# Transformer trunk layer: gated mLSTM, pooling branch, squared-ReLU feed-forward with seven-product blocks

A Trainium2 kernel in Tile, and a series of changes to it. Each change is traced through the code, then its result is given.

The kernel takes 1,024 tokens in two halves of 512: projections, causal convolution, a pooled branch and a chunked mLSTM feed `out_proj`, layer norm, a squared-ReLU feed-forward and a second layer norm. Every large product is three matmuls over `F32R` high and low parts, which ScalarE and VectorE make, mostly in `split`. A software clock interleaves the work in trace order: `later` queues a stage, and `tick` runs what is due between matmul groups. Many activations live in `bigp` until `early.close()`, after which `fq` takes over that memory for feed-forward weights and hidden blocks; `wp` holds split operands, and `mm`, `ml` and `tr` are the PSUM tags. Tile tracks each tile's accesses, inserts the semaphore waits, and gives a slot to a new tile only after all accessors of the old one.

## The inputs

The reference program's inputs, by name, type and shape:

~~~text
x: float32 [1, 1024, 1024]
w_in: float32 [1, 1024, 2568]
b_gate: float32 [1, 8]
w_conv: float32 [1, 4, 1024]
hn_g: float32 [1, 512]
w_pool: float32 [1, 4, 128, 128]
pool_scale: float32 [1, 512]
w_out: float32 [1, 1024, 1024]
ln1_g: float32 [1, 1024]
ln1_b: float32 [1, 1024]
w_ff1: float32 [1, 1024, 4096]
w_ff2: float32 [1, 4096, 1024]
ln2_g: float32 [1, 1024]
ln2_b: float32 [1, 1024]
~~~

## The kernel

This version passes the check below.

~~~python
import math
from contextlib import ExitStack
import concourse.bass as bass
import concourse.tile as tile
from concourse import mybir
from concourse._compat import with_exitstack
from concourse.masks import make_identity
F32 = mybir.dt.float32
F32R = mybir.dt.float32r
I32 = mybir.dt.int32
AF = mybir.ActivationFunctionType
ALU = mybir.AluOpType
P = 128
ALPHA = 2.0 ** 0.25
EPS = 1e-5
NEG = -1.0e30
@with_exitstack
def trunk_layer(ctx: ExitStack, tc: tile.TileContext, x, w_in, b_gate, w_conv, hn_g,
                w_pool, pool_scale, w_out, ln1_g, ln1_b, w_ff1, w_ff2, ln2_g, ln2_b, out):
    nc = tc.nc
    pe, act, dve, pool, sp = nc.tensor, nc.scalar, nc.vector, nc.gpsimd, nc.sync
    x, out = x[0], out[0]
    w_in, b_gate, w_conv, hn_g = w_in[0], b_gate[0:1], w_conv[0], hn_g[0:1]
    w_pool, pool_scale, w_out = w_pool[0], pool_scale[0], w_out[0]
    w_ff1, w_ff2 = w_ff1[0], w_ff2[0]
    S, D = x.shape
    DFF = w_ff1.shape[1]
    KB = D // P
    NH = 4
    HT = 512
    TT = HT // P
    OQ, OK, OV, OO, OP = 0, 512, 1024, 1544, 2056
    const = ctx.enter_context(tc.tile_pool(name="const", bufs=1))
    wp = ctx.enter_context(tc.tile_pool(name="wp", bufs=14))
    rawp = ctx.enter_context(tc.tile_pool(name="rawp", bufs=6))
    zp = ctx.enter_context(tc.tile_pool(name="zp", bufs=8))
    small = ctx.enter_context(tc.tile_pool(name="small", bufs=2))
    ps_mm = ctx.enter_context(tc.tile_pool(name="ps_mm", bufs=4, space=bass.MemoryType.PSUM))
    ps_ml = ctx.enter_context(tc.tile_pool(name="ps_ml", bufs=2, space=bass.MemoryType.PSUM))
    ps_tr = ctx.enter_context(tc.tile_pool(name="ps_tr", bufs=2, space=bass.MemoryType.PSUM))
    dram = ctx.enter_context(tc.tile_pool(name="dram", bufs=2, space=bass.MemoryType.DRAM))
    early = ExitStack()
    bigp = early.enter_context(tc.tile_pool(name="bigp", bufs=39))
    gsp = early.enter_context(tc.tile_pool(name="gsp", bufs=1))
    cnt = [0]
    anchor = [None]
    def nm(s):
        cnt[0] += 1
        return f"{s}_{cnt[0]}"
    def big(shape, dt=F32, name="b"):
        return bigp.tile(shape, dt, tag="big", name=nm(name))
    def sml(shape, tag, bufs=2):
        return small.tile(shape, F32, tag=tag, name=nm(tag), bufs=bufs)
    def mmps(shape):
        return ps_mm.tile(shape, F32, tag="mm", name=nm("mm"))
    def mlps(shape):
        return ps_ml.tile(shape, F32, tag="ml", name=nm("ml"))
    def trps(shape):
        return ps_tr.tile(shape, F32, tag="tr", name=nm("tr"))
    def split(hi, lo, src):
        act.copy(hi, src)
        dve.tensor_tensor(lo, src, hi.bitcast(F32), ALU.subtract)
    def after(ins, anchor, wait=False):
        tc.add_manual_dep(
            ins.ins, anchor.ins.name,
            mybir.DependencyInfo(mybir.DependencyClass.Sync if wait else mybir.DependencyClass.NoSync, mybir.DependencyReason.DATA),
            reason="start of the load")
    def wpiece(src, n, before=None):
        raw = rawp.tile([P, 2, n], F32, tag="raw", name=nm("raw"))
        sp.dma_start(raw, src)
        if before is not None:
            before()
        hi = wp.tile([P, 2, n], F32R, tag="w", name=nm("whi"))
        lo = wp.tile([P, 2, n], F32R, tag="w", name=nm("wlo"))
        split(hi, lo, raw)
        return hi, lo
    def wcols(w, c0, n, lo=0, hi=KB // 2, split_after=None):
        ps = []
        for i in range(lo, hi):
            src = w[2 * i * P:2 * (i + 1) * P, c0:c0 + n].rearrange("(two p) c -> p two c", p=P)
            ps.append(wpiece(src, n, split_after))
        return ps
    def mm3(ps, lh, ll, rh, rl, start, stop, grow=False):
        pe.matmul(ps, lhsT=lh, rhs=rh, start=start, stop=False, skip_group_check=grow)
        pe.matmul(ps, lhsT=lh, rhs=rl, start=False, stop=False, skip_group_check=grow)
        return pe.matmul(ps, lhsT=ll, rhs=rh, start=False, stop=stop, skip_group_check=grow)
    clock = [0]
    tasks = []
    def later(lag, fn):
        tasks.append((clock[0] + lag, len(tasks), fn))
    def tick(n=1):
        for _ in range(n):
            clock[0] += 1
            while True:
                due = [t for t in tasks if t is not None and t[0] <= clock[0]]
                if not due:
                    break
                t = min(due)
                tasks[t[1]] = None
                t[2]()
    ident = const.tile([P, P], F32, name="ident")
    make_identity(nc, ident)
    ones = const.tile([1, P], F32, name="ones")
    pool.memset(ones, 1.0)
    zcol = const.tile([16, 1], F32, name="zcol")
    pool.memset(zcol, 0.0)
    tri = const.tile([P, P], F32, name="tri")
    pool.memset(tri, 1.0)
    pool.affine_select(out=tri, in_=tri, pattern=[[1, P]], compare_op=ALU.is_ge, fill=0.0,
                       base=0, channel_multiplier=-1)
    mask = const.tile([P, P], F32, name="mask")
    pool.memset(mask, 0.0)
    pool.affine_select(out=mask, in_=mask, pattern=[[1, P]], compare_op=ALU.is_ge, fill=NEG,
                       base=0, channel_multiplier=-1)
    rcnt = const.tile([P, 16], F32, name="rcnt")
    for t in range(16):
        pool.memset(rcnt[:, t:t + 1], 1.0 / (t + 1))
    xraw = {}
    def load_x(jp, hc, parts=1):
        raw = rawp.tile([P, 2, 512], F32, tag="raw", name=nm("xraw"))
        n = 2 // parts
        for i in range(0, 2, n):
            sp.dma_start(raw[:, i:i + n, :], x[(2 * jp + i) * P:(2 * jp + i + n) * P, hc * 512:(hc + 1) * 512]
                         .rearrange("(two p) c -> p two c", p=P))
        xraw[jp, hc] = raw
    xT = {}
    def xT_alloc(hf):
        for kb in range(KB):
            if hf == 0:
                t = zp.tile([P, 2, HT], F32R, tag="z", name=nm("xT"))
            elif kb < 3:
                t = wp.tile([P, 2, HT], F32R, tag="w", name=nm("xT"))
            elif kb < 4:
                t = rawp.tile([P, 2, HT], F32R, tag="raw", name=nm("xT"))
            else:
                xT[hf, kb] = (big([P, HT], F32R, "xTh"), big([P, HT], F32R, "xTl"))
                continue
            xT[hf, kb] = (t[:, 0, :], t[:, 1, :])
    def x_transpose(hf, j, hc):
        raw = xraw[hf * 2 + j, hc]
        for kp in range(2 * hc, 2 * hc + 2):
            ps = trps([P, 2, 2, P])
            for b in range(2):
                for a in range(2):
                    kc = (2 * kp + a) % 4
                    pe.transpose(ps[:, a, b, :], raw[:, b, kc * P:(kc + 1) * P], ident)
            for a in range(2):
                hi, lo = xT[hf, 2 * kp + a]
                split(hi[:, 2 * j * P:(2 * j + 2) * P], lo[:, 2 * j * P:(2 * j + 2) * P],
                      ps[:, a].rearrange("p b t -> p (b t)"))
    xT_alloc(0)
    load_x(0, 0, 2)
    load_x(0, 1)
    with tc.manual_schedule(engines={mybir.EngineType.Activation, mybir.EngineType.DVE}):
        w_first = wcols(w_in, OO, 512, 0, 1, split_after=lambda: x_transpose(0, 0, 0))
        w_first += wcols(w_in, OO, 512, 1, 2, split_after=lambda: x_transpose(0, 0, 1))
    w_first += wcols(w_in, OO, 512, 2, 4)
    epsc = const.tile([P, 1], F32, name="epsc")
    pool.memset(epsc, EPS)
    bg = const.tile([P, 8], F32, name="bg")
    hng = big([P, 512], name="hng")
    prow = big([36, P], name="prow")
    pcol = const.tile([P, 36], F32, name="pcol")
    wpl = big([P, 4, P], name="wpl")
    wph, wpll = big([P, 4, P], F32R, "wph"), big([P, 4, P], F32R, "wpll")
    def load_small():
        for t, src in ((hng, hn_g.to_broadcast([P, 512])),
                       (prow[0:32, :], w_conv.rearrange("j (b p) -> (j b) p", p=P)),
                       (prow[32:36, :], pool_scale.rearrange("(b p) -> b p", p=P)),
                       (wpl, w_pool.rearrange("g c d -> c g d")),
                       (bg, b_gate.to_broadcast([P, 8]))):
            after(pool.dma_start(t, src), anchor[0])
    def small_parameters():
        ps = trps([P, 36])
        pe.transpose(ps, prow, ident[:36, :36])
        dve.tensor_copy(pcol, ps)
        split(wph, wpll, wpl)
    qkc = const.tile([P, 8, 3], F32, name="qkc")
    pc = const.tile([P, 4, 15], F32, name="pc")
    pool.memset(qkc, 0.0)
    pool.memset(pc, 0.0)
    mst = const.tile([1, 4], F32, name="mst")
    pool.memset(mst, 0.0)
    og, v1, qT, kT, gt, yTp, yTm = {}, {}, {}, {}, {}, {}, {}
    def o_evac(c, ps):
        if c < TT:
            og[c] = big([P, 512], name="og")
        else:
            if c % 2 == 0:
                og["pair"] = zp.tile([P, 2, 512], F32, tag="z", name=nm("og"))
            og[c] = og["pair"][:, c % 2, :]
        src = ps
        if c >= TT:
            act.copy(og[c], ps)
            src = og[c]
        def gate():
            act.activation(og[c], src, AF.Sigmoid)
            pool.tensor_tensor(og[c], og[c], hng, ALU.mult)
        if c < TT:
            gate()
        else:
            later(6, gate)
    def proj_o(hf):
        w = w_first if hf == 0 else wcols(w_in, OO, 512)
        for jp in range(TT // 2):
            js = (2 * jp, 2 * jp + 1)
            if hf == 0 and jp == 1:
                for hc in range(2):
                    load_x(1, hc)
                    x_transpose(0, 1, hc)
            pss = [mmps([P, 512]) for _ in js]
            for kb in range(KB):
                wh, wl = w[kb // 2]
                for j, ps in zip(js, pss):
                    s = slice(j * P, (j + 1) * P)
                    anchor[0] = mm3(ps, xT[hf, kb][0][:, s], xT[hf, kb][1][:, s],
                                    wh[:, kb % 2, :], wl[:, kb % 2, :], kb == 0, kb == KB - 1)
                if hf == 0 and jp == 0 and kb == 0:
                    load_small()
                if kb == 3:
                    tick()
            for j, ps in zip(js, pss):
                o_evac(hf * TT + j, ps)
            tick()
    def proj_vg(hf):
        w = wcols(w_in, OV, 520)
        gt[hf] = sml([P, TT, 8], "gt")
        for j in range(TT):
            c = hf * TT + j
            s = slice(j * P, (j + 1) * P)
            v1[c] = big([P, 4, 129], name="v1")
            pool.memset(v1[c][:, :, 128:129], 1.0)
            parts = ((0, 256), (256, 264))
            pss = [mmps([P, 264]) for _ in parts]
            for kb in range(KB):
                wh, wl = w[kb // 2]
                for ps, (c0, n) in zip(pss, parts):
                    mm3(ps[:, :n], xT[hf, kb][0][:, s], xT[hf, kb][1][:, s],
                        wh[:, kb % 2, c0:c0 + n], wl[:, kb % 2, c0:c0 + n], kb == 0, kb == KB - 1)
            for part, ps in enumerate(pss):
                act.copy(v1[c][:, 2 * part:2 * part + 2, 0:128],
                         ps[:, 0:256].rearrange("p (h d) -> p h d", d=P))
            dve.tensor_tensor(gt[hf][:, j, :], pss[1][:, 256:264], bg, ALU.add)
            tick()
    def chan_mm(hf, w, cbs):
        pss = [mmps([P, HT]) for _ in cbs]
        for kb in range(KB):
            wh, wl = w[kb // 2]
            for cb, ps in zip(cbs, pss):
                s = slice(cb * P, (cb + 1) * P)
                anchor[0] = mm3(ps, wh[:, kb % 2, s], wl[:, kb % 2, s], xT[hf, kb][0], xT[hf, kb][1],
                                kb == 0, kb == KB - 1)
            if kb == 3:
                tick()
        return pss
    def proj_qk(hf, which, w=None):
        w = w or wcols(w_in, (OQ, OK)[which], 512)
        dst = (qT, kT)[which]
        for j in range(TT):
            c = hf * TT + j
            if hf == 0:
                dst[c] = big([P, 4, P], name="qk")
            else:
                if which == 1:
                    qT["pair", c] = zp.tile([P, 2, 4, P], F32, tag="z", name=nm("qk"))
                dst[c] = qT["pair", c][:, which]
        for cp in (0, 2):
            for cb, ps in zip((cp, cp + 1), chan_mm(hf, w, (cp, cp + 1))):
                b = 4 * which + cb
                u = big([P, HT + 3], name="u")
                dve.tensor_copy(u[:, 0:3], qkc[:, b, :])
                act.copy(u[:, 3:], ps)
                if hf == 0:
                    dve.tensor_copy(qkc[:, b, :], u[:, HT:HT + 3])
                a = big([P, HT], name="cv")
                dve.tensor_scalar(a, u[:, 0:HT], pcol[:, b:b + 1], None, op0=ALU.mult)
                for j in range(1, 4):
                    dve.scalar_tensor_tensor(a, u[:, j:j + HT], pcol[:, 8 * j + b:8 * j + b + 1], a,
                                             op0=ALU.mult, op1=ALU.add)
                for j in range(TT):
                    act.activation(dst[hf * TT + j][:, cb, :], a[:, j * P:(j + 1) * P], AF.Silu)
            tick()
        return w
    def pool_mean(hf, g, ps):
        win = 2 << g
        u = big([P, HT + 15], name="pu")
        pool.tensor_copy(u[:, 0:15], pc[:, g, :])
        act.copy(u[:, 15:], ps)
        if hf == 0:
            pool.tensor_copy(pc[:, g, :], u[:, HT:HT + 15])
        sa = big([P, HT + 15], name="ps")
        dve.tensor_tensor(sa[:, 1:], u[:, 1:], u[:, :HT + 14], ALU.add)
        step = 2
        while step < win:
            sb = big([P, HT + 15], name="ps")
            lo = 2 * step - 1
            dve.tensor_tensor(sb[:, lo:], sa[:, lo:], sa[:, lo - step:HT + 15 - step], ALU.add)
            sa = sb
            step *= 2
        if hf == 0:
            tmp = sml([P, 16], "ptmp", 1)
            pool.tensor_tensor(tmp[:, :win], sa[:, 15:15 + win], rcnt[:, :win], ALU.mult)
            pool.tensor_tensor(tmp[:, :win], tmp[:, :win], u[:, 15:15 + win], ALU.subtract)
        d = sa[:, 15:]
        dve.scalar_tensor_tensor(d, d, 1.0 / win, u[:, 15:], op0=ALU.mult, op1=ALU.subtract)
        if hf == 0:
            pool.tensor_copy(d[:, :win], tmp[:, :win])
        dh, dl = big([P, HT], F32R, "dh"), big([P, HT], F32R, "dl")
        dve.tensor_copy(dh, d)
        dve.tensor_tensor(dl, d, dh.bitcast(F32), ALU.subtract)
        return dh, dl
    def pool_map(hf, g, dh, dl):
        yp = mlps([P, HT])
        mm3(yp, wph[:, g, :], wpll[:, g, :], dh, dl, True, True)
        sc = pcol[:, 32 + g:33 + g]
        yh, yl = big([P, HT], F32R, "yph"), big([P, HT], F32R, "ypl")
        act.activation(yh, yp, AF.Copy, scale=sc)
        dve.scalar_tensor_tensor(yl, yp, sc, yh.bitcast(F32), op0=ALU.mult, op1=ALU.subtract)
        yTp[hf, g] = (yh, yl)
    def proj_p(hf):
        w = wcols(w_in, OP, 512)
        for gp in (0, 2):
            for g, ps in zip((gp, gp + 1), chan_mm(hf, w, (gp, gp + 1))):
                d = pool_mean(hf, g, ps)
                later(4, lambda g=g, d=d: pool_map(hf, g, *d))
            tick()
    G = {}
    def gates_stages(hf):
        g8 = gt[hf]
        iv, fv = g8[:, :, 0:4], g8[:, :, 4:8]
        v3 = lambda t: t.rearrange("p (c h) -> p c h", h=4)
        af, u, lnu, t1 = (sml([P, 16], n, 1) for n in ("g_af", "g_u", "g_ln", "g_t1"))
        lf = sml([P, 16], "g_lf", 1)
        ab = sml([P, 2, 16], "g_ab")
        dve.scalar_tensor_tensor(v3(af), fv, -1.0, fv, op0=ALU.mult, op1=ALU.min)
        act.activation(af, af, AF.Exp)
        dve.tensor_scalar(u, af, 1.0, None, op0=ALU.add)
        act.activation(lnu, u, AF.Ln)
        dve.scalar_tensor_tensor(t1, u, -1.0, af, op0=ALU.add, op1=ALU.subtract)
        dve.reciprocal(u, u)
        dve.tensor_tensor(t1, t1, u, ALU.mult)
        dve.tensor_tensor(t1, lnu, t1, ALU.subtract)
        dve.scalar_tensor_tensor(v3(lf), fv, 0.0, v3(t1), op0=ALU.min, op1=ALU.subtract)
        yield
        pa = trps([P, 16])
        pe.matmul(pa, lhsT=tri, rhs=lf, start=True, stop=True)
        dve.tensor_copy(ab[:, 0, :], pa)
        dve.tensor_tensor(v3(ab[:, 1, :]), iv, v3(ab[:, 0, :]), ALU.subtract)
        yield
        pt = trps([16, 2, P])
        for i in range(2):
            pe.transpose(pt[:, i, :], ab[:, i, :], ident)
        abT = big([16, 2, P], name="g_abT")
        dve.tensor_copy(abT, pt)
        cm = big([16, P], name="g_cm")
        dve.tensor_tensor_scan(cm, zcol.to_broadcast([16, P]), abT[:, 1, :], -3.0e38, op0=ALU.add, op1=ALU.max)
        yield
        pr = trps([1, 2, 16])
        pe.transpose(pr[:, 0, :], abT[:, 0, P - 1:P], ident[:16, :16])
        pe.transpose(pr[:, 1, :], cm[:, P - 1:P], ident[:16, :16])
        row = sml([1, 2, 16], "g_row", 1)
        dve.tensor_copy(row, pr)
        dve.tensor_tensor(row[:, 1, :], row[:, 1, :], row[:, 0, :], ALU.add)
        m = sml([1, 20], "g_m", 1)
        gm = sml([1, 16], "g_gm", 1)
        dve.tensor_copy(m[:, 0:4], mst)
        for c in range(TT):
            s, s2 = slice(4 * c, 4 * c + 4), slice(4 * c + 4, 4 * c + 8)
            dve.tensor_tensor(gm[:, s], row[:, 0, s], m[:, s], ALU.add)
            dve.tensor_tensor(m[:, s2], gm[:, s], row[:, 1, s], ALU.max)
        dve.tensor_copy(mst, m[:, 16:20])
        rr = sml([1, 2, 16], "g_rr", 1)
        dve.tensor_tensor(rr[:, 0, :], row[:, 0, :], m[:, 4:20], ALU.subtract)
        dve.tensor_tensor(rr[:, 1, :], gm, m[:, 4:20], ALU.subtract)
        yield
        pb = trps([P, 2, 16])
        pe.matmul(pb.rearrange("p a b -> p (a b)"), lhsT=ones, rhs=rr.rearrange("p a b -> p (a b)"),
                  start=True, stop=True)
        so, ep = sml([P, 16], "g_so"), sml([P, 16], "g_ep")
        act.activation(so, pb[:, 1, :], AF.Exp)
        dve.tensor_tensor(ep, ab[:, 1, :], pb[:, 0, :], ALU.add)
        act.activation(ep, ep, AF.Exp)
        pm = trps([16, 1])
        pe.transpose(pm, m[:, 0:16], ident[:1, :1])
        mp = sml([16, 1], "g_mp", 1)
        dve.tensor_copy(mp, pm)
        gs = big([16, 2, P], name="g_gs")
        dve.tensor_scalar(gs[:, 0, :], cm, mp, -1.0, op0=ALU.max, op1=ALU.mult)
        act.activation(gs[:, 1, :], gs[:, 0, :], AF.Exp, bias=mp)
        th = big([16, P], name="g_th")
        dve.scalar_tensor_tensor(th, gs[:, 0, :], 0.5 * math.log(P), abT[:, 0, :],
                                 op0=ALU.add, op1=ALU.subtract)
        act.activation(th, th, AF.Exp)
        yield
        pth = trps([P, 16])
        pe.transpose(pth, th, ident[:16, :16])
        thr = sml([P, 16], "g_thr")
        dve.tensor_copy(thr, pth)
        dr = dram.tile([2, 16, P], F32, tag="bounce", name=nm("bounce"))
        act.dma_start(dr.rearrange("a r t -> r a t"), gs)
        G[hf] = dict(so=so, ep=ep, b=ab, thr=thr, dr=dr)
    def gates(hf):
        st = gates_stages(hf)
        for lag in (0, 2, 3, 5, 6, 8):
            later(lag, lambda: next(st, None))
    def rsqrt_eps(v, n):
        w, y, t = (sml([P, n], f"r{n}_{i}") for i in "wyt")
        dve.tensor_scalar(w, v, EPS, None, op0=ALU.add)
        dve.tensor_scalar(y.bitcast(I32), w.bitcast(I32), 1, None, op0=ALU.logical_shift_right)
        dve.tensor_scalar(y.bitcast(I32), y.bitcast(I32), -1, 0x5F3759DF, op0=ALU.mult, op1=ALU.add)
        dve.tensor_scalar(w, w, -0.5, None, op0=ALU.mult)
        for _ in range(3):
            if n == 1:
                dve.scalar_tensor_tensor(t, y, y, w, op0=ALU.mult, op1=ALU.mult)
            else:
                dve.tensor_tensor(t, y, y, ALU.mult)
                dve.tensor_tensor(t, t, w, ALU.mult)
            dve.scalar_tensor_tensor(y, t, 1.5, y, op0=ALU.add, op1=ALU.mult)
        return y
    C = big([P, 4, 129], name="C")
    def mlstm_stages(c):
        hf, j = divmod(c, TT)
        g = G[hf]
        last = c == S // P - 1
        ng = big([P, 4, P], name="ng")
        si = big([P, 4, P], name="si") if c else None
        for i, t in ((0, ng), (1, si))[:2 if c else 1]:
            src = g["dr"][i, 4 * j:4 * j + 4, :]
            sp.dma_start(t.rearrange("p h t -> p (h t)"),
                         src.rearrange("h t -> (h t)").unsqueeze(0).to_broadcast([P, 512]))
        pool.tensor_tensor(ng, ng, mask.unsqueeze(1).to_broadcast([P, 4, P]), ALU.add)
        for h in range(4):
            act.activation(ng[:, h, :], ng[:, h, :], AF.Exp, bias=g["b"][:, 1, 4 * j + h:4 * j + h + 1])
        yield
        q, k, v = qT[c], kT[c], v1[c]
        ps = mlps([P, 4, P])
        for h in range(4):
            pe.matmul(ps[:, h, :], lhsT=k[:, h, :], rhs=q[:, h, :], start=True, stop=True)
        dve.tensor_tensor(ng, ng, ps, ALU.mult)
        if c:
            pool.tensor_tensor(si, si, q, ALU.mult)
        if not last:
            pk = trps([P, 4, P])
            for h in range(4):
                pe.transpose(pk[:, h, :], k[:, h, :], ident)
            kt = big([P, 4, P], name="kt")
            act.copy(kt, pk)
            vs = big([P, 4, 129], name="vs")
            pool.tensor_tensor(vs, v, g["ep"][:, 4 * j:4 * j + 4].unsqueeze(2).to_broadcast([P, 4, 129]),
                               ALU.mult)
        yield
        o = big([P, 4, 129], name="o")
        for hp in range(2):
            po = mlps([P, 2, 129])
            for i in range(2):
                h = 2 * hp + i
                if c:
                    pe.matmul(po[:, i, :], lhsT=si[:, h, :], rhs=C[:, h, :], start=True, stop=False)
                pe.matmul(po[:, i, :], lhsT=ng[:, h, :], rhs=v[:, h, :], start=(c == 0), stop=True)
            act.copy(o[:, 2 * hp:2 * hp + 2, :], po)
        if not last:
            for hp in range(2):
                pcl = mlps([P, 2, 129])
                for i in range(2):
                    h = 2 * hp + i
                    pe.matmul(pcl[:, i, :], lhsT=kt[:, h, :], rhs=vs[:, h, :], start=True, stop=True)
                if c == 0:
                    dve.tensor_copy(C[:, 2 * hp:2 * hp + 2, :], pcl)
                else:
                    for i in range(2):
                        h = 2 * hp + i
                        dve.scalar_tensor_tensor(C[:, h, :], C[:, h, :],
                                                 g["so"][:, 4 * j + h:4 * j + h + 1], pcl[:, i, :],
                                                 op0=ALU.mult, op1=ALU.add)
        r, st, mv, w = sml([P, 4], "n_r"), sml([P, 4, 6], "n_st"), sml([P, 4, 2], "n_mv"), sml([P, 4], "n_w")
        den = o[:, :, 128]
        dve.scalar_tensor_tensor(r, den, -1.0, den, op0=ALU.mult, op1=ALU.max)
        dve.tensor_tensor(r, r, g["thr"][:, 4 * j:4 * j + 4], ALU.max)
        dve.reciprocal(r, r)
        for h in range(4):
            dve.bn_stats(st[:, h, :], o[:, h, 0:128])
            dve.bn_aggr(mv[:, h, :], st[:, h, :])
        dve.tensor_tensor(w, mv[:, :, 1], r, ALU.mult)
        dve.tensor_tensor(w, w, r, ALU.mult)
        w = rsqrt_eps(w, 4)
        dve.tensor_tensor(w, w, r, ALU.mult)
        y = big([P, 4, P], name="y")
        for h in range(4):
            dve.tensor_scalar(y[:, h, :], o[:, h, 0:128], mv[:, h, 0:1], w[:, h:h + 1],
                              op0=ALU.subtract, op1=ALU.mult)
        dve.tensor_tensor(y.rearrange("p h d -> p (h d)"), y.rearrange("p h d -> p (h d)"), og[c], ALU.mult)
        yield
        pt = trps([P, 4, P])
        for h in range(4):
            pe.transpose(pt[:, h, :], y[:, h, :], ident)
        yh, yl = big([P, 4, P], F32R, "ymh"), big([P, 4, P], F32R, "yml")
        split(yh, yl, pt)
        yTm[c] = (yh, yl)
    def mlstm(hf):
        for i in range(TT):
            st = mlstm_stages(hf * TT + i)
            for lag in (max(2 * i - 2, 0), 2 * i + (i == 0), 2 * i + 2, min(2 * i + 5, 10)):
                later(lag, lambda st=st: next(st, None))
    def ln_stats(t, n, tag):
        return sml([P, n, 2, 6], f"{tag}_st{n}"), sml([P, n, 2], f"{tag}_mv{n}")
    def ln_rsqrt(v, n):
        s, w, t = (sml([P, n], f"l{n}_{i}") for i in "swt")
        act.activation(s, v, AF.Sqrt, bias=epsc)
        dve.tensor_scalar(w, v, EPS, -0.5, op0=ALU.add, op1=ALU.mult)
        dve.reciprocal(s, s)
        if n == 1:
            dve.scalar_tensor_tensor(t, s, s, w, op0=ALU.mult, op1=ALU.mult)
        else:
            dve.tensor_tensor(t, s, s, ALU.mult)
            dve.tensor_tensor(t, t, w, ALU.mult)
        dve.scalar_tensor_tensor(s, t, 1.5, s, op0=ALU.add, op1=ALU.mult)
        return s
    def ln_apply(zt, mv, i, r, gs, b):
        shift = sml([P, 1], "l_sh", 4)
        dve.scalar_tensor_tensor(shift, mv[:, i, 0:1], -1.0, r, op0=ALU.mult, op1=ALU.mult)
        act.activation(zt, zt, AF.Identity, scale=r, bias=shift)
        if len(gs) == 1:
            dve.tensor_tensor(zt, zt, gs[0], ALU.mult)
        else:
            for e in range(2):
                dve.tensor_tensor(zt[:, e, :], zt[:, e, :], gs[e], ALU.mult)
        pool.dma_start(zt.rearrange("p e c -> p (e c)"), b.to_broadcast([P, 1024]), accum_op=ALU.add)
    z = {}
    zt, ln1 = {}, {}
    def out_proj(e, gs):
        w = wcols(w_out, e * 512, 512)
        if e == 1:
            first_weights()
        for cp in range(0, S // P, 2):
            xr = rawp.tile([P, 2, 512], F32, tag="raw", name=nm("xres"))
            sp.dma_start(xr, x[cp * P:(cp + 2) * P, e * 512:(e + 1) * 512].rearrange("(two p) c -> p two c", p=P))
            pss = [mmps([P, 512]) for _ in range(2)]
            for n, kb in enumerate((4, 5, 6, 7, 0, 1, 2, 3)):
                wh, wl = w[kb // 2]
                for c, ps in zip((cp, cp + 1), pss):
                    hf, j = divmod(c, TT)
                    if kb >= 4:
                        lh, ll = (t[:, j * P:(j + 1) * P] for t in yTp[hf, kb - 4])
                    else:
                        lh, ll = (t[:, kb, :] for t in yTm[c])
                    mm3(ps, lh, ll, wh[:, kb % 2, :], wl[:, kb % 2, :], n == 0, n == KB - 1)
                if n == 3:
                    tick()
            if e == 0:
                ln1[cp] = (small.tile([P, 2, 2, 6], F32, tag="l1_st", name=nm("l1_st"), bufs=4),
                           sml([P, 2, 2], "l1_mv"))
            st, mv = ln1[cp]
            for i, ps in enumerate(pss):
                c = cp + i
                if e == 0:
                    zt[c] = zp.tile([P, 2, 512], F32, tag="z", name=nm("z"))
                    for d in range(2):
                        z[c, d] = zt[c][:, d, :]
                dve.scalar_tensor_tensor(z[c, e], xr[:, i, :], ALPHA, ps, op0=ALU.mult, op1=ALU.add)
                dve.bn_stats(st[:, i, e, :], z[c, e])
            if e == 1:
                for i in range(2):
                    dve.bn_aggr(mv[:, i, :], st[:, i])
                late = cp % TT == 2
                if late:
                    for i, d in ((0, 0), (0, 1), (1, 0), (1, 1)):
                        zs = z[cp + i, d]
                        dve.scalar_tensor_tensor(zs, zs, mv[:, i, 0:1], gs[d], op0=ALU.subtract, op1=ALU.mult)
                r = ln_rsqrt(mv[:, :, 1], 2)
                for i in range(2):
                    if late:
                        for d in range(2):
                            zs = z[cp + i, d]
                            dve.scalar_tensor_tensor(zs, zs, r[:, i:i + 1], gs[2 + d], op0=ALU.mult, op1=ALU.add)
                    else:
                        ln_apply(zt[cp + i], mv, i, r[:, i:i + 1], gs[:2], ln1_b)
            if e == 1 and cp % TT == 2:
                x1_later(cp // TT)
            tick()
    xq = {}
    def x1_transpose(hf, kbs, alloc, start=None):
        for kb in kbs:
            if kb % 2 == 0:
                xq[kb // 4, hf, kb % 4 // 2] = alloc()
            t = xq[kb // 4, hf, kb % 4 // 2]
            ps = trps([P, TT, P])
            for j in range(TT):
                t0 = pe.transpose(ps[:, j, :], z[hf * TT + j, kb // 4][:, (kb % 4) * P:(kb % 4 + 1) * P], ident)
                if start is not None:
                    after(t0, start)
            act.copy(t[:, kb % 2, :], ps.rearrange("p j t -> p (j t)"))
    def x_second(j):
        for hc in range(2):
            load_x(2 + j, hc)
        if j == 0:
            xT_alloc(1)
        later(1, lambda: x_transpose(1, j, 0))
        later(1, lambda: x_transpose(1, j, 1))
    def rawt(name):
        return rawp.tile([P, 2, 512], F32, tag="raw", name=nm(name))
    def x1_later(hf):
        if hf == 0:
            for i, lag in enumerate((3, 3, 4, 4)):
                later(lag, lambda i=i: x1_transpose(0, (2 * i, 2 * i + 1), lambda: rawt("x1")))
            later(4, first_tokens)
            later(5, lambda: first_weights(2))
    def quad(name="q"):
        return fq.tile([P, 2, 512], F32, tag="q", name=nm(name))
    def opnd(t):
        hi = wp.tile([P, 2, 512], F32R, tag="w", name=nm("oh"))
        lo = wp.tile([P, 2, 512], F32R, tag="w", name=nm("ol"))
        split(hi, lo, t)
        return hi, lo
    NR = DFF // 1024
    C2 = range(2)
    flip = [0]
    def aux():
        flip[0] ^= 1
        return (mlps, trps)[flip[0]]([P, 512])
    banks = [lambda: mmps([P, 512]), aux]
    STEPS = [(p, kk) for p in C2 for kk in C2]
    def product(L, R, ps, first, outer="k", ms=range(4), steps=STEPS):
        its = [(s, m) for s in steps for m in ms] if outer == "k" else \
            [(s, m) for m in ms for s in steps]
        for (p, kk), m in its:
            s = slice(m * P, (m + 1) * P)
            anchor[0] = mm3(ps[m], L[p][0][:, kk, s], L[p][1][:, kk, s], R[p][0][:, kk, :], R[p][1][:, kk, :],
                            first and p == 0 and kk == 0, p == 1 and kk == 1, not first)
    WQ1 = {1: ((0, 0),), 7: ((0, 0), (1, 0)), 5: ((1, 0), (1, 1)), 6: ((1, 0), (1, 1), (0, 0)),
           3: ((1, 0), (1, 1), (0, 0), (0, 1)), 2: ((0, 1),), 4: ((1, 1),)}
    WQ2 = {1: ((0, 0),), 5: ((0, 0), (0, 1)), 6: ((0, 0), (0, 1), (1, 1)),
           4: ((0, 0), (0, 1), (1, 1), (1, 0)), 3: ((1, 1),), 7: ((1, 1), (0, 1)), 2: ((1, 0),)}
    def w_source(r, ph, q, p):
        if ph == 0:
            f, k = q
            return w_ff1[k * 512 + p * 256:k * 512 + (p + 1) * 256,
                         r * 1024 + f * 512:r * 1024 + (f + 1) * 512].rearrange("(two p) c -> p two c", p=P)
        f, d = q
        r0 = r * 1024 + f * 512 + p * 256
        return w_ff2[r0:r0 + 256, d * 512:(d + 1) * 512].rearrange("(two p) c -> p two c", p=P)
    grown = {}
    def weights(r, ph, i, hold):
        parts = (WQ1, WQ2)[ph][i]
        for p in C2:
            t, have = grown.pop((r, ph, parts[:-1], p), (None, 0)) if len(parts) > 1 else (None, 0)
            if t is None:
                t = quad("w")
                load = sp.dma_start(t, w_source(r, ph, parts[0], p))
                if hold is not None:
                    after(load, hold, True)
                have = 1
            for q in parts[have:]:
                pool.dma_start(t, w_source(r, ph, q, p), accum_op=ALU.add)
            grown[r, ph, parts, p] = (t, len(parts))
    def operands(r, ph, i):
        return [opnd(grown[r, ph, (WQ1, WQ2)[ph][i], p][0]) for p in C2]
    ORDER = ((1, 5, 6, 3, 7, 2, 4), (1, 2, 5, 6, 3, 7, 4))
    CHAIN = {1: 0, 6: 0, 7: 0, 4: 0, 2: 1, 5: 1, 3: 1}
    FIRST = (1, 2, 5)
    jobs = [(r, ph, i) for r in range(NR) for ph in C2
            for i in ORDER[(r, ph) in ((0, 0), (NR - 1, 1))]]
    xs = {}
    xt = {}
    XSRC = {1: (0, 0), 2: (1, 0), 6: (0, 0), 5: "t1", 7: (0, 1), 3: (1, 1), 4: (1, 0)}
    def x_sums(i, p):
        b11, b12, b21, b22 = (xq.get((k, t, p)) for k in C2 for t in C2)
        if i == 5:
            xt[p] = rawt("xt")
            dve.tensor_tensor(xt[p], b11, b12, ALU.subtract)
        elif i == 6:
            dve.scalar_tensor_tensor(b11, xt[p], -1.0, b22, op0=ALU.mult, op1=ALU.subtract)
        elif i == 7:
            dve.tensor_tensor(b12, b22, b12, ALU.subtract)
        elif i == 4:
            dve.scalar_tensor_tensor(b21, b11, -1.0, b21, op0=ALU.mult, op1=ALU.subtract)
    def x_right(r, i):
        res = []
        for p in C2:
            if r == 0:
                x_sums(i, p)
                t = xt[p] if i == 5 else xq[(*XSRC[i], p)]
                res.append(opnd(t))
                d = dram.tile([P, 2, 512], F32, tag=f"xs{i}{p}", name=nm("xs"), bufs=1)
                pool.dma_start(d, t)
                xs[i, p] = d
            else:
                t = rawt("xs")
                after(sp.dma_start(t, xs[i, p]), anchor[0])
                res.append(opnd(t))
        return res
    H = {}
    def h_left(i):
        res = []
        for p in C2:
            if i == 5:
                H["s", p] = quad("hs")
                dve.tensor_tensor(H["s", p], H[1, 0, p], H[1, 1, p], ALU.subtract)
                dve.tensor_tensor(H[1, 0, p], H[0, 0, p], H[1, 0, p], ALU.subtract)
            elif i == 6:
                dve.tensor_tensor(H[0, 0, p], H["s", p], H[0, 0, p], ALU.subtract)
            elif i == 3:
                dve.tensor_tensor(H["s", p], H[0, 0, p], H[0, 1, p], ALU.add)
            key = {1: (0, 0), 5: "s", 6: (0, 0), 3: "s", 7: (1, 0), 2: (0, 1), 4: (1, 1)}[i]
            res.append(opnd(H["s", p] if key == "s" else H[(*key, p)]))
        return res
    firsts = {}
    def first_weights(i=1):
        firsts[i] = []
        for p in C2:
            t = rawt("w")
            sp.dma_start(t, w_source(0, 0, WQ1[i][0], p))
            firsts[i].append(opnd(t))
    def first_tokens():
        firsts["x"] = x_right(0, 1)
    def prep(n):
        r, ph, i = jobs[n]
        if n == 0:
            L, R = firsts[1], firsts["x"]
        elif n == 1:
            L, R = firsts[2], x_right(r, i)
        elif ph == 0:
            L, R = operands(r, ph, i), x_right(r, i)
        else:
            L, R = h_left(i), operands(r, ph, i)
        k = n + 1 + (n == 0)
        if n != 1 and k < len(jobs):
            weights(*jobs[k], ends[n - 3] if 3 <= n <= 6 else None)
        return L, R
    def evict1(i, ps):
        for m in range(4):
            p, mm = divmod(m, 2)
            if i in (1, 6, 5):
                key = {1: (0, 0), 6: (1, 0), 5: (1, 1)}[i]
                if mm == 0:
                    H[(*key, p)] = quad("h")
                act.copy(H[(*key, p)][:, mm, :], ps[m])
            elif i in (2, 7, 3):
                t = H[(*{2: (0, 0), 7: (1, 1), 3: (1, 0)}[i], p)]
                dve.tensor_tensor(t[:, mm, :], t[:, mm, :], ps[m], ALU.add)
                if mm:
                    dve.scalar_tensor_tensor(t, t, 0.0, t, op0=ALU.min if i == 7 else ALU.max, op1=ALU.mult)
            else:
                if mm == 0:
                    H[0, 1, p] = quad("h")
                t = H[0, 1, p]
                act.activation(t[:, mm, :], ps[m], AF.Relu, scale=-1.0)
                if mm:
                    dve.tensor_tensor(t, t, t, ALU.mult)
    def evict2(i, ps, r):
        t, d, sign = {1: (0, 0, 1), 2: (0, 0, 1), 6: (0, 1, -1), 3: (0, 1, 1), 5: (1, 1, 1), 7: (1, 1, -1),
                      4: (1, 0, 1)}[i]
        op = ALU.add if sign == 1 else ALU.subtract
        final = r == NR - 1 and i in (2, 3, 7, 4)
        for j in range(4):
            c = t * 4 + j
            zs = z[c, d]
            if final:
                if c not in ln2:
                    ln2[c] = sml([P, 8], "l2_sum", 8)
                dve.scalar_tensor_tensor(zs, ps[j], float(sign), zs, op0=ALU.mult, op1=ALU.add,
                                         accum_out=ln2[c][:, d:d + 1])
                if i in (3, 4):
                    finish(c)
            elif r == 0 and i in (1, 6, 5, 4):
                dve.scalar_tensor_tensor(zs, zs, ALPHA, ps[j], op0=ALU.mult, op1=op)
            else:
                dve.tensor_tensor(zs, zs, ps[j], op)
    ln2, gb2 = {}, []
    def finish(c):
        q = ln2[c]
        neg, ss, s, w, u, shift = (q[:, k:k + 1] for k in range(2, 8))
        zf, (g, b) = zt[c], gb2
        dve.tensor_scalar(neg, q[:, 0:1], q[:, 1:2], -1.0 / 1024, op0=ALU.add, op1=ALU.mult)
        act.activation(quad("sq"), zf, AF.Square, bias=neg, accum_out=ss)
        if c >= 5:
            dve.scalar_tensor_tensor(zf, zf, neg, g, op0=ALU.add, op1=ALU.mult)
        act.activation(s, ss, AF.Sqrt, bias=epsc, scale=1.0 / 1024)
        dve.tensor_scalar(w, ss, -0.5 / 1024, -0.5 * EPS, op0=ALU.mult, op1=ALU.add)
        dve.reciprocal(s, s)
        dve.scalar_tensor_tensor(u, s, s, w, op0=ALU.mult, op1=ALU.mult)
        dve.scalar_tensor_tensor(s, u, 1.5, s, op0=ALU.add, op1=ALU.mult)
        if c < 5:
            dve.tensor_tensor(shift, neg, s, ALU.mult)
            act.activation(zf, zf, AF.Identity, scale=s, bias=shift)
            dve.tensor_tensor(zf, zf, g, ALU.mult)
            pool.dma_start(zf, b, accum_op=ALU.add)
            sp.dma_start(out[c * P:(c + 1) * P, :], zf.rearrange("p e c -> p (e c)"))
            return
        for e in C2:
            dve.scalar_tensor_tensor(z[c, e], z[c, e], s, b[:, e, :], op0=ALU.mult, op1=ALU.add)
            (act if c == 7 else pool if c == 5 else sp).dma_start(out[c * P:(c + 1) * P, e * 512:(e + 1) * 512], z[c, e])
    proj_o(0)
    small_parameters()
    proj_p(0)
    proj_vg(0)
    gates(0)
    later(1, lambda: x_second(0))
    later(3, lambda: x_second(1))
    proj_qk(0, 0)
    w_k = proj_qk(0, 1)
    proj_qk(1, 1, w_k)
    later(1, lambda: mlstm(0))
    proj_vg(1)
    gates(1)
    proj_o(1)
    proj_qk(1, 0)
    later(1, lambda: mlstm(1))
    proj_p(1)
    gs1 = [gsp.tile([P, 512], F32, name=f"lngb{e}") for e in range(4)]
    for e in range(4):
        src = (ln1_g, ln1_b)[e // 2][0:1, e % 2 * 512:(e % 2 + 1) * 512]
        after(pool.dma_start(gs1[e], src.to_broadcast([P, 512])), anchor[0])
    out_proj(0, gs1)
    out_proj(1, gs1)
    early.close()
    fq = ctx.enter_context(tc.tile_pool(name="fq", bufs=21, reuse_waits="tile"))
    open_ps, ends = {}, []
    ready = prep(0)
    for n, (r, ph, i) in enumerate(jobs):
        L, R = ready
        if n + 1 < len(jobs) and n != 1:
            ready = prep(n + 1)
        which = CHAIN[i]
        if i in FIRST:
            open_ps[which] = [banks[which ^ ph]() for _ in range(4)]
        ps = open_ps[which]
        if (r, ph, i) == (NR - 1, 1, 5):
            for v in (ln2_g, ln2_b):
                t = quad("lngb")
                after(pool.dma_start(t.rearrange("p e c -> p (e c)"), v.to_broadcast([P, 1024])), anchor[0])
                gb2.append(t)
        fin = r == NR - 1 and ph == 1 and i in (2, 3, 7, 4)
        if n == 1:
            product(L, R, ps, True, "k", (1, 3), STEPS[:3])
            x1_transpose(1, range(KB), lambda: quad("x1"), anchor[0])
            ready = prep(2)
            product(L, R, ps, True, "k", (1, 3), STEPS[3:])
            product(L, R, ps, True, "k", (0, 2))
        else:
            product(L, R, ps, i in FIRST, "m" if fin else "k")
        ends.append(anchor[0])
        if ph == 0:
            evict1(i, ps)
        else:
            evict2(i, ps, r)
_INS = ["x", "w_in", "b_gate", "w_conv", "hn_g", "w_pool", "pool_scale", "w_out",
        "ln1_g", "ln1_b", "w_ff1", "w_ff2", "ln2_g", "ln2_b"]
def kernel(**inputs):
    import numpy as _np
    import concourse.bacc as _bacc
    from concourse.bass_utils import run_bass_kernel_spmd as _run
    nc = _bacc.Bacc("TRN2", target_bir_lowering=False, num_devices=1)
    arrays, args = {}, []
    for name in _INS:
        a = _np.ascontiguousarray(inputs[name])
        arrays[f"in_{name}_dram"] = a
        args.append(nc.dram_tensor(f"in_{name}_dram", a.shape, mybir.dt.from_np(a.dtype),
                                   kind="ExternalInput").ap())
    shape = tuple(inputs["x"].shape)
    args.append(nc.dram_tensor("out_0_dram", shape, F32, kind="ExternalOutput").ap())
    with tile.TileContext(nc) as tc:
        trunk_layer(tc, *args)
    r = _run(nc, [arrays], core_ids=[0])
    return r.results[0]["out_0_dram"]
~~~

## The check

Each version is built for the chip and then run in the instruction-level simulator with its race detector on. The run must end, and the outputs must be finite and agree with the reference within bounds. A version can fail by a data race (a PSUM bank conflict among them), a semaphore race, a deadlock, NaN or inf, wrong values, a read of memory that it has not written, or a refusal by the build. The simulator fills memory that was never written with NaN and refuses most reads of bytes that still belong to an earlier tile. Tile gives a tile its slot at its first write; tiles of one tag take their slots in the order in which the code first writes them, while other ready work may be reordered; a deadlock over slots is found when the kernel is built.

## Change 1, to the kernel above

~~~diff
--- before.py
+++ after.py
@@ -645,9 +645,7 @@
             t, have = grown.pop((r, ph, parts[:-1], p), (None, 0)) if len(parts) > 1 else (None, 0)
             if t is None:
                 t = quad("w")
-                load = sp.dma_start(t, w_source(r, ph, parts[0], p))
-                if hold is not None:
-                    after(load, hold, True)
+                sp.dma_start(t, w_source(r, ph, parts[0], p))
                 have = 1
             for q in parts[have:]:
                 pool.dma_start(t, w_source(r, ph, q, p), accum_op=ALU.add)
~~~

The loads that `weights` issues on `sp` no longer carry the `Sync` dependency on an earlier product's last matmul, and `hold` becomes unused. Two things are to be checked: whether each `quad("w")` load still waits for the last reader of the memory its `fq` slot covers, `bigp` and `gsp` tiles included, and whether every accumulating `pool.dma_start` in `weights` follows the load of the same `t`.

Six loads carried the edge: those of `prep(4)`, `prep(5)` and `prep(6)`, for jobs 5, 6 and 7. `hold` was a matmul of `product`, which reads `wp` tiles made by `opnd` and never a `q` tile. Each load is its tile's first write, so its slot is granted there, after every accessor of the former owner. In code order at most 10 of the 21 `q` slots are live at these loads. `fq` is 21 × 4,096 = 86,016 bytes against 39 × 2,112 = 82,368 in `bigp`, so it reaches 3,648 bytes into `gsp`; those tiles' releases include the `gs` readers of `out_proj(1, gs1)`. The slot wait protects every byte.

Of the six, job 5's pair gets a second part, `(1, 0)`, in the same call, and job 7's pair grows in later calls. Each `accum_op=ALU.add` reads and writes the `t` that the load wrote, so the tracked dependency makes `pool` wait for the load's full completion count. The Trainium skill's page "DMA: Bandwidth & Descriptors" requires that wait before an accumulate. The order of load and accumulate never came from `hold`.

Verdict: it passes the check.

Result: the version passed the check.

## Change 2, to the kernel above

~~~diff
--- before.py
+++ after.py
@@ -382,7 +382,7 @@
         act.activation(ep, ep, AF.Exp)
         pm = trps([16, 1])
         pe.transpose(pm, m[:, 0:16], ident[:1, :1])
-        mp = sml([16, 1], "g_mp", 1)
+        mp = sml([16, 1], "g_mp")
         dve.tensor_copy(mp, pm)
         gs = big([16, 2, P], name="g_gs")
         dve.tensor_scalar(gs[:, 0, :], cm, mp, -1.0, op0=ALU.max, op1=ALU.mult)
~~~

The tag `g_mp` in the pool `small` gets two slots in place of one, so the two calls of `gates` use separate `mp` slots. Two things are to be checked: whether the enlarged `small` still fits in SBUF beside `const`, `wp`, `rawp`, `zp`, `bigp` and `gsp`, and whether both readers of `mp`, the `gs` scalar and the `Exp` bias, see the `mp` of their own half.

Per partition, with tiles padded to 32 bytes, `const` takes 2,752 bytes, `wp` 14 × 4,160 = 58,240, `rawp` 6 × 4,160 = 24,960, `zp` 8 × 4,096 = 32,768, `bigp` 39 × 2,112 = 82,368 and `gsp` 8,192. `small` took 3,328, and a second `[16, 1]` tile adds 32. The sum is 212,640. The Trainium skill's page "SBUF — State Buffer" leaves 224 − 16, about 208 KiB, so the pools fit.

`gates_stages` runs twice, and each generator binds its own `mp`: two tiles, two slots, no reuse. The first half's `dve.tensor_copy(mp, pm)` is traced at clock 18 and the second's at clock 34. In each generator the `gs[:, 0, :]` instruction and the `bias=mp` activation name that local tile after the copy, so both wait for it as tracked reads. `pm` comes from `m`, whose single `g_m` slot passes to the second half only after the first half's transpose has read it. Each half reads its own values.

Verdict: it passes the check.

Result: the version passed the check.

## Change 3, to the kernel above

~~~diff
--- before.py
+++ after.py
@@ -60,10 +60,10 @@
     def split(hi, lo, src):
         act.copy(hi, src)
         dve.tensor_tensor(lo, src, hi.bitcast(F32), ALU.subtract)
-    def after(ins, anchor, wait=False):
+    def after(ins, anchor):
         tc.add_manual_dep(
             ins.ins, anchor.ins.name,
-            mybir.DependencyInfo(mybir.DependencyClass.Sync if wait else mybir.DependencyClass.NoSync, mybir.DependencyReason.DATA),
+            mybir.DependencyInfo(mybir.DependencyClass.NoSync, mybir.DependencyReason.DATA),
             reason="start of the load")
     def wpiece(src, n, before=None):
         raw = rawp.tile([P, 2, n], F32, tag="raw", name=nm("raw"))
@@ -618,8 +618,8 @@
         flip[0] ^= 1
         return (mlps, trps)[flip[0]]([P, 512])
     banks = [lambda: mmps([P, 512]), aux]
-    STEPS = [(p, kk) for p in C2 for kk in C2]
-    def product(L, R, ps, first, outer="k", ms=range(4), steps=STEPS):
+    def product(L, R, ps, first, outer="k", ms=range(4)):
+        steps = [(p, kk) for p in C2 for kk in C2]
         its = [(s, m) for s in steps for m in ms] if outer == "k" else \
             [(s, m) for m in ms for s in steps]
         for (p, kk), m in its:
@@ -646,8 +646,8 @@
             if t is None:
                 t = quad("w")
                 load = sp.dma_start(t, w_source(r, ph, parts[0], p))
-                if hold is not None:
-                    after(load, hold, True)
+                if hold:
+                    after(load, anchor[0])
                 have = 1
             for q in parts[have:]:
                 pool.dma_start(t, w_source(r, ph, q, p), accum_op=ALU.add)
@@ -724,7 +724,7 @@
             L, R = h_left(i), operands(r, ph, i)
         k = n + 1 + (n == 0)
         if n != 1 and k < len(jobs):
-            weights(*jobs[k], ends[n - 3] if 3 <= n <= 6 else None)
+            weights(*jobs[k], n > 0)
         return L, R
     def evict1(i, ps):
         for m in range(4):
@@ -814,11 +814,13 @@
     out_proj(1, gs1)
     early.close()
     fq = ctx.enter_context(tc.tile_pool(name="fq", bufs=21, reuse_waits="tile"))
-    open_ps, ends = {}, []
     ready = prep(0)
+    open_ps = {}
     for n, (r, ph, i) in enumerate(jobs):
         L, R = ready
-        if n + 1 < len(jobs) and n != 1:
+        if n == 1:
+            x1_transpose(1, range(KB), lambda: quad("x1"))
+        if n + 1 < len(jobs):
             ready = prep(n + 1)
         which = CHAIN[i]
         if i in FIRST:
@@ -830,15 +832,7 @@
                 after(pool.dma_start(t.rearrange("p e c -> p (e c)"), v.to_broadcast([P, 1024])), anchor[0])
                 gb2.append(t)
         fin = r == NR - 1 and ph == 1 and i in (2, 3, 7, 4)
-        if n == 1:
-            product(L, R, ps, True, "k", (1, 3), STEPS[:3])
-            x1_transpose(1, range(KB), lambda: quad("x1"), anchor[0])
-            ready = prep(2)
-            product(L, R, ps, True, "k", (1, 3), STEPS[3:])
-            product(L, R, ps, True, "k", (0, 2))
-        else:
-            product(L, R, ps, i in FIRST, "m" if fin else "k")
-        ends.append(anchor[0])
+        product(L, R, ps, i in FIRST, "m" if fin else "k")
         if ph == 0:
             evict1(i, ps)
         else:
~~~

Job 1's product runs whole after `x1_transpose` and `prep(2)`, and weight loads get `NoSync` edges behind the latest matmul in place of `Sync` holds. Two things are to be checked: whether `tr`, `w` and `q` slots can be granted in the new first-write order without a cycle, and whether each load in `weights` waits for its `fq` slot's earlier readers without the `Sync` edge.

`x1_transpose` writes eight `tr` tiles one after another, each freed by its `act.copy` into one of four `x1` quads. With the two weight tiles and two `H` tiles, 8 of 21 `q` slots are live. Job 1's banks alternate `tr`, `ml`, `tr`, `ml` and are first written later, in `product`, when both `tr` slots are free. Its operands hold 8 `w` slots, and `prep(2)` asks for 8 more of the 14. Six fit; the last pair, `R[1]`, waits. Job 1's product needs nothing from `prep(2)`, and its `p` = 0 steps release four `w` tiles. The pair then gets its slots, and no circle closes.

A load in `weights` is its quad's first write, so the slot waits for all accessors of the earlier tile. Readers of `q` tiles are `opnd`, `x_sums`, `h_left`, the evictions, `finish` and DMAs; no matmul reads one, so an edge to a `product` matmul guarded no bytes. The `NoSync` edge points at a matmul traced earlier and only orders scheduling. The slot wait suffices.

Verdict: it passes the check.

Result: the version passed the check.

## Change 4, on top of change 3

~~~diff
--- before.py
+++ after.py
@@ -40,8 +40,7 @@
     ps_tr = ctx.enter_context(tc.tile_pool(name="ps_tr", bufs=2, space=bass.MemoryType.PSUM))
     dram = ctx.enter_context(tc.tile_pool(name="dram", bufs=2, space=bass.MemoryType.DRAM))
     early = ExitStack()
-    bigp = early.enter_context(tc.tile_pool(name="bigp", bufs=39))
-    gsp = early.enter_context(tc.tile_pool(name="gsp", bufs=1))
+    bigp = early.enter_context(tc.tile_pool(name="bigp", bufs=42))
     cnt = [0]
     anchor = [None]
     def nm(s):
@@ -329,8 +328,8 @@
         g8 = gt[hf]
         iv, fv = g8[:, :, 0:4], g8[:, :, 4:8]
         v3 = lambda t: t.rearrange("p (c h) -> p c h", h=4)
-        af, u, lnu, t1 = (sml([P, 16], n, 1) for n in ("g_af", "g_u", "g_ln", "g_t1"))
-        lf = sml([P, 16], "g_lf", 1)
+        af, u, lnu, t1 = (sml([P, 16], n) for n in ("g_af", "g_u", "g_ln", "g_t1"))
+        lf = sml([P, 16], "g_lf")
         ab = sml([P, 2, 16], "g_ab")
         dve.scalar_tensor_tensor(v3(af), fv, -1.0, fv, op0=ALU.mult, op1=ALU.min)
         act.activation(af, af, AF.Exp)
@@ -358,18 +357,18 @@
         pr = trps([1, 2, 16])
         pe.transpose(pr[:, 0, :], abT[:, 0, P - 1:P], ident[:16, :16])
         pe.transpose(pr[:, 1, :], cm[:, P - 1:P], ident[:16, :16])
-        row = sml([1, 2, 16], "g_row", 1)
+        row = sml([1, 2, 16], "g_row")
         dve.tensor_copy(row, pr)
         dve.tensor_tensor(row[:, 1, :], row[:, 1, :], row[:, 0, :], ALU.add)
-        m = sml([1, 20], "g_m", 1)
-        gm = sml([1, 16], "g_gm", 1)
+        m = sml([1, 20], "g_m")
+        gm = sml([1, 16], "g_gm")
         dve.tensor_copy(m[:, 0:4], mst)
         for c in range(TT):
             s, s2 = slice(4 * c, 4 * c + 4), slice(4 * c + 4, 4 * c + 8)
             dve.tensor_tensor(gm[:, s], row[:, 0, s], m[:, s], ALU.add)
             dve.tensor_tensor(m[:, s2], gm[:, s], row[:, 1, s], ALU.max)
         dve.tensor_copy(mst, m[:, 16:20])
-        rr = sml([1, 2, 16], "g_rr", 1)
+        rr = sml([1, 2, 16], "g_rr")
         dve.tensor_tensor(rr[:, 0, :], row[:, 0, :], m[:, 4:20], ALU.subtract)
         dve.tensor_tensor(rr[:, 1, :], gm, m[:, 4:20], ALU.subtract)
         yield
@@ -382,7 +381,7 @@
         act.activation(ep, ep, AF.Exp)
         pm = trps([16, 1])
         pe.transpose(pm, m[:, 0:16], ident[:1, :1])
-        mp = sml([16, 1], "g_mp", 1)
+        mp = sml([16, 1], "g_mp")
         dve.tensor_copy(mp, pm)
         gs = big([16, 2, P], name="g_gs")
         dve.tensor_scalar(gs[:, 0, :], cm, mp, -1.0, op0=ALU.max, op1=ALU.mult)
@@ -578,16 +577,14 @@
                 x1_later(cp // TT)
             tick()
     xq = {}
-    def x1_transpose(hf, kbs, alloc, start=None):
+    def x1_transpose(hf, kbs, alloc):
         for kb in kbs:
             if kb % 2 == 0:
                 xq[kb // 4, hf, kb % 4 // 2] = alloc()
             t = xq[kb // 4, hf, kb % 4 // 2]
             ps = trps([P, TT, P])
             for j in range(TT):
-                t0 = pe.transpose(ps[:, j, :], z[hf * TT + j, kb // 4][:, (kb % 4) * P:(kb % 4 + 1) * P], ident)
-                if start is not None:
-                    after(t0, start)
+                pe.transpose(ps[:, j, :], z[hf * TT + j, kb // 4][:, (kb % 4) * P:(kb % 4 + 1) * P], ident)
             act.copy(t[:, kb % 2, :], ps.rearrange("p j t -> p (j t)"))
     def x_second(j):
         for hc in range(2):
@@ -618,10 +615,10 @@
         flip[0] ^= 1
         return (mlps, trps)[flip[0]]([P, 512])
     banks = [lambda: mmps([P, 512]), aux]
-    def product(L, R, ps, first, outer="k", ms=range(4)):
+    def product(L, R, ps, first, outer="k"):
         steps = [(p, kk) for p in C2 for kk in C2]
-        its = [(s, m) for s in steps for m in ms] if outer == "k" else \
-            [(s, m) for m in ms for s in steps]
+        its = [(s, m) for s in steps for m in range(4)] if outer == "k" else \
+            [(s, m) for m in range(4) for s in steps]
         for (p, kk), m in its:
             s = slice(m * P, (m + 1) * P)
             anchor[0] = mm3(ps[m], L[p][0][:, kk, s], L[p][1][:, kk, s], R[p][0][:, kk, :], R[p][1][:, kk, :],
@@ -639,15 +636,13 @@
         r0 = r * 1024 + f * 512 + p * 256
         return w_ff2[r0:r0 + 256, d * 512:(d + 1) * 512].rearrange("(two p) c -> p two c", p=P)
     grown = {}
-    def weights(r, ph, i, hold):
+    def weights(r, ph, i):
         parts = (WQ1, WQ2)[ph][i]
         for p in C2:
             t, have = grown.pop((r, ph, parts[:-1], p), (None, 0)) if len(parts) > 1 else (None, 0)
             if t is None:
                 t = quad("w")
-                load = sp.dma_start(t, w_source(r, ph, parts[0], p))
-                if hold:
-                    after(load, anchor[0])
+                sp.dma_start(t, w_source(r, ph, parts[0], p))
                 have = 1
             for q in parts[have:]:
                 pool.dma_start(t, w_source(r, ph, q, p), accum_op=ALU.add)
@@ -724,7 +719,7 @@
             L, R = h_left(i), operands(r, ph, i)
         k = n + 1 + (n == 0)
         if n != 1 and k < len(jobs):
-            weights(*jobs[k], n > 0)
+            weights(*jobs[k])
         return L, R
     def evict1(i, ps):
         for m in range(4):
@@ -806,7 +801,7 @@
     proj_qk(1, 0)
     later(1, lambda: mlstm(1))
     proj_p(1)
-    gs1 = [gsp.tile([P, 512], F32, name=f"lngb{e}") for e in range(4)]
+    gs1 = [big([P, 512], name="lngb") for _ in range(4)]
     for e in range(4):
         src = (ln1_g, ln1_b)[e // 2][0:1, e % 2 * 512:(e % 2 + 1) * 512]
         after(pool.dma_start(gs1[e], src.to_broadcast([P, 512])), anchor[0])
~~~

The `lngb` tiles move from `gsp` into `bigp`, now 42 slots; the gate tags get two slots each, and ordering edges on weight loads and unused parameters go. Two things are to be checked: whether 42 `big` slots cover all live tiles while `gs1` holds four through `out_proj(1, gs1)`, and whether each `weights` load still waits for the earlier owners of its `fq` slot's memory.

`bigp` takes 42 × 2,112 = 88,704 bytes where 39 slots and `gsp` took 90,560, and the gate tags add 768, so the total shrinks. In code order 37 `big` tiles are live after `proj_p(1)`, and `gs1` makes 41. Up to there, and in chunk 5, the count peaks at 42, when `o` is first written in chunks 0, 1, 4 and 5. At chunk 6 there are 42 live before `o`. Its two `po` groups need only the two `ml` slots and are the last readers of that chunk's `ng`, `si` and `v1`. The second group needs nothing from `o`, so three slots free and `o` gets one. At the end 16 `yTp`, 16 `yTm` and 4 `lngb` tiles remain. The slots suffice.

`fq` needs 21 × 4,096 = 86,016 bytes, all inside the former `bigp`. Each load is its quad's first write and waits for every accessor of the tiles below, the `out_proj` matmuls and `gs` readers included, and later for `opnd`. The dropped edges were `NoSync`, so no wait goes with them.

Verdict: it passes the check.

Result: the version passed the check.

## Change 5, on top of change 1

~~~diff
--- before.py
+++ after.py
@@ -358,18 +358,18 @@
         pr = trps([1, 2, 16])
         pe.transpose(pr[:, 0, :], abT[:, 0, P - 1:P], ident[:16, :16])
         pe.transpose(pr[:, 1, :], cm[:, P - 1:P], ident[:16, :16])
-        row = sml([1, 2, 16], "g_row", 1)
+        row = sml([1, 2, 16], "g_row")
         dve.tensor_copy(row, pr)
         dve.tensor_tensor(row[:, 1, :], row[:, 1, :], row[:, 0, :], ALU.add)
-        m = sml([1, 20], "g_m", 1)
-        gm = sml([1, 16], "g_gm", 1)
+        m = sml([1, 20], "g_m")
+        gm = sml([1, 16], "g_gm")
         dve.tensor_copy(m[:, 0:4], mst)
         for c in range(TT):
             s, s2 = slice(4 * c, 4 * c + 4), slice(4 * c + 4, 4 * c + 8)
             dve.tensor_tensor(gm[:, s], row[:, 0, s], m[:, s], ALU.add)
             dve.tensor_tensor(m[:, s2], gm[:, s], row[:, 1, s], ALU.max)
         dve.tensor_copy(mst, m[:, 16:20])
-        rr = sml([1, 2, 16], "g_rr", 1)
+        rr = sml([1, 2, 16], "g_rr")
         dve.tensor_tensor(rr[:, 0, :], row[:, 0, :], m[:, 4:20], ALU.subtract)
         dve.tensor_tensor(rr[:, 1, :], gm, m[:, 4:20], ALU.subtract)
         yield
~~~

The gate tags `g_row`, `g_m`, `g_gm` and `g_rr` in the pool `small` get two slots each in place of one. Two things are to be checked: whether the enlarged `small` still fits in SBUF beside `bigp`, `gsp` and the other open pools, and whether the second half's `m[:, 0:4]` still takes the first half's final value, which is carried through `mst`.

The added slots, padded to 32 bytes per partition, are 128 bytes for `g_row`, 96 for `g_m`, 64 for `g_gm` and 128 for `g_rr`: 416 in all, so `small` grows from 3,328 to 3,744. Below `gsp` stand `const` with 2,752, `wp` with 14 × 4,160 = 58,240, `rawp` with 6 × 4,160 = 24,960, `zp` with 8 × 4,096 = 32,768, `small`, and `bigp` with 39 × 2,112 = 82,368. That is 204,832 bytes. The Trainium skill's page "SBUF — State Buffer" gives 224 KiB less 16 KiB of descriptor scratch, 212,992 bytes, so no more than 8,160 are left. `gsp` holds four `[P, 512]` tiles of 2,048 bytes, 8,192 in all. It does not fit.

The carry itself is ordered: `dve.tensor_copy(mst, m[:, 16:20])` is traced at clock 17 and the second half's `dve.tensor_copy(m[:, 0:4], mst)` at clock 33, a tracked read of the single `mst` tile whatever slots `m` has. Pool placement comes before any instruction runs, so the build stops at `gsp`.

Verdict: the build refuses it.

Result: the version was refused by the build.

~~~text
ValueError: Not enough space for pool "gsp" with 8 kb per partition, max_allocated=0 in MemoryType.SB. There was 7.8125 kb per partition left
  Pool allocated at kernel.py:44
  line 860, in kernel: trunk_layer(tc, *args)
~~~
